# A change to a kernel

A Trainium2 kernel in raw Bass. Each change is traced through the code before it is run; then its result is given, and at the end why.

## The inputs

From the reference program:

~~~python
D_MODEL = 1024
BATCH = 1
SEQ = 256
DEPTH = 2
CHUNK = 64
N_MIXERS = 2
N_A_LAYERS = (DEPTH + 1) // 2
N_B_LAYERS = DEPTH // 2
EPS = 1e-6
RET_HEADS = 4
RET_QK_DIM = D_MODEL // RET_HEADS
RET_V_DIM = 2 * RET_QK_DIM
RET_V_WIDTH = RET_HEADS * RET_V_DIM
RET_IN_WIDTH = 2 * D_MODEL + 2 * RET_V_WIDTH
ROPE_BASE = 10000.0
SGU_BLOCK = 128
SGU_GROUPS = 8
SGU_FFN = 6 * D_MODEL
SGU_HALF = SGU_FFN // 2
SGU_GROUP_DIM = SGU_HALF // SGU_GROUPS
PEER_HEADS = 8
PEER_NKEYS = 128
PEER_EXPERTS = PEER_NKEYS * PEER_NKEYS
PEER_KEY_DIM = 256
PEER_HALF = PEER_KEY_DIM // 2
PEER_TOPK = 16
PEER_TOKEN_BLOCK = 128
DEPTH_2 = 1
MEM_LEN = 256
ATT_WIDTH = D_MODEL // 2
HEAD_DIM = 64
N_ATT_HEADS = ATT_WIDTH // HEAD_DIM
CONV_WIDTH = D_MODEL - ATT_WIDTH
CONV_K = 3
DILATED_PATTERNS = ((128, 1), (512, 4), (2048, 16))
N_MEM_HEADS = 4
MEM_HEAD_DIM = D_MODEL // N_MEM_HEADS
D_FF = 4 * D_MODEL
NORM_EPS = 1e-6
NEG_INF = -1e30
IN_COLS = 3 * ATT_WIDTH + 3 * CONV_WIDTH
def setup_inputs(seed=0):
    out = dict(first_inputs(seed))
    for name, value in second_inputs(seed + 1).items():
        if name != "x":
            out[name + "_2"] = value
    return out
def setup_inputs(seed=0):
    import zlib
    import numpy as np
    out = dict(_drawn_inputs(seed))
    spreads = {}
    factors = {'sgu_b_in': 4.619,
     'sgu_ln_g': 4.043,
     'sgu_ln_b': 7.774,
     'g_mix_2': 3.757,
     'g_attn_out_2': 8.0,
     'g_conv_out_2': 8.0,
     'g_xattn_2': 8.0,
     'g_mem_2': 8.0,
     'g_mlp_2': 4.993,
     'g_final_2': 2.736}
    for name, (base, spread) in spreads.items():
        noise = np.random.default_rng([zlib.crc32(name.encode()), seed]).standard_normal(out[name].shape)
        drawn = base * np.exp(spread * noise) if base else spread * noise
        out[name] = __import__('jax').numpy.asarray(drawn.astype(out[name].dtype))
    for name, factor in factors.items():
        out[name] = (out[name] * factor).astype(out[name].dtype)
    return out
~~~

## The kernel

This version passes the check below. Parts that the changes do not touch are left out, as marked.

~~~python
import collections
from contextlib import ExitStack
import numpy as np
import concourse.bass as bass
from concourse import mybir
F32 = mybir.dt.float32
F32R = mybir.dt.float32r
BF16 = mybir.dt.bfloat16
I32 = mybir.dt.int32
U32 = mybir.dt.uint32
ALU = mybir.AluOpType
ACT = mybir.ActivationFunctionType
AX_X = mybir.AxisListType.X
P = 128
D = 1024
S = 256
TT = S // P
KD = D // P
# ... lines 19 to 33 left out
HD = 64
# ... lines 35 to 40 left out
BK = 4
ROW_SLOTS = 8
DOTS = 16
DIAGS = 4
STEPS = 16
# ... lines 46 to 76 left out
def pick_slots():
    opened = 2 * [{0: (0, 1, 2, 3, 4, 6, 7), OPEN_AT: (5,)}]
    at, before, held = [], [], {}
# ... lines 80 to 91 left out
MODS = [(0, 1), (0, 0), (1, 0), (1, 1), (0, 2), (0, 3), (0, 4), (0, 5), (1, 2), (1, 3), (1, 4), (1, 5)]
# ... lines 93 to 96 left out
def ada_places():
    place, before, held = [], [], {}
# ... lines 99 to 141 left out
def two_blocks(nc, w, out):
    MATS = matrices(w)
    blocks, first_block_of = [], {}
# ... lines 145 to 149 left out
    SUM = sums_in_order()
# ... lines 151 to 166 left out
    with ExitStack() as ctx:
        def sb(name, shape, dt=F32):
            return ctx.enter_context(nc.sbuf_tensor(name, shape, dt))
        def sem(name):
            return ctx.enter_context(nc.semaphore(name))
# ... lines 172 to 199 left out
        hT_high, hT_low = at("hT_high", 0, KD, S, dt=F32R), at("hT_low", 2048, KD, S, dt=F32R)
        hT = (hT_high, hT_low)
        first_rows = [at(f"first{k}", (8192 + 2048 * k) if k < 7 else 2048, 2, D) for k in range(KD)]
# ... lines 203 to 205 left out
        r_qT, r_kT = at("r_qT", 4096, KD, S), at("r_kT", 6144, KD, S)
# ... lines 207 to 212 left out
        p_s, p_qT, p_keysT = at("p_s", 4096, TT, 2048), at("p_qT", 18432, 2, 4, S), at("p_keysT", 20480, 16, P)
# ... lines 214 to 235 left out
        m_kT = nc.alloc_sbuf_tensor_at("m_kT", [P, KD, S], F32, offset=mod_base + 8192)[:]
# ... lines 237 to 242 left out
        b_mT = (at("b_m_high", 12296, KD, S, dt=F32R), at("b_m_low", 14344, KD, S, dt=F32R))
# ... lines 244 to 246 left out
        n_qT, n_p, n_pT = at("n_qT", 6144, KD, S), at("n_p", 8192, 2, TT, S), at("n_pT", 9216, 2, TT, S)
        n_oT = (at("n_o_high", 10240, KD, S, dt=F32R), at("n_o_low", 12288, KD, S, dt=F32R))
        f_a = (at("f_a_high", 4096, 32, S, dt=F32R), at("f_a_low", 12288, 32, S, dt=F32R))
        f_t, f_out = at("f_t", 20480, 2, 4, S), at("f_out", 20480, TT, D)
        part, ss_last = ms, hp[1][:, 0:TT]
        final_gain, mix_gain, x_gain, f_gain, out_gain = gain[:, 0, :], mod[:, 1, 1, :], gain[:, 1, :], gain[:, 0, :], gain[:, 1, :]
        pair = [ctx.enter_context(nc.psum_tensor(f"pair{i}", [P, 2, 512], F32)) for i in range(3)]
        small = [ctx.enter_context(nc.psum_tensor(f"small{i}", [P, 512], F32)) for i in range(2)]
        w_in = [sem(f"w_in{i}") for i in range(R)]
        w_high, w_low = sem("w_high"), sem("w_low")
        t_high = sem("t_high")
        w_used = sem("w_used")
        sum_ready = sem("sum_ready")
        sum_taken = [sem(f"sum_taken{i}") for i in range(3)]
        small_ready = sem("small_ready")
        small_taken = [sem(f"small_taken{i}") for i in range(2)]
        x_in, c_in, cst_in, bias_in = sem("x_in"), sem("c_in"), sem("cst_in"), sem("bias_in")
# ... lines 264 to 269 stand in the diff
        first_in = [sem(f"first_in{k}") for k in range(KD)]
        first_bias_in, first_used = sem("first_bias_in"), sem("first_used")
        ada_in = {a: sem(f"ada_in_{a[0]}{a[1]}") for a in ada_rows}
        ada_used, bias_zero = sem("ada_used"), sem("bias_zero")
        mod_gain_in, mod_gain_used = sem("mod_gain_in"), sem("mod_gain_used")
        kv_ready, kv_taken, mem_gain_in = sem("kv_ready"), sem("kv_taken"), sem("mem_gain_in")
        rope_ang, rope_raw, rope_ready = sem("rope_ang"), sem("rope_raw"), sem("rope_ready")
        scores_ready = sem("scores_ready")
        y_sq, y_ms, y_root, yg_ready = sem("y_sq"), sem("y_ms"), sem("y_root"), sem("yg_ready")
        keys_in = sem("keys_in")
# ... lines 280 to 296 left out
            def did(ins, signal=step, value=None):
                if signal is step:
                    count[0] += 1
                    value = count[0]
                ins.then_inc(signal, 1)
                pending[signal.name] = (signal, value)
# ... lines 303 to 307 left out
        def wait_block_free(eng, old):
            if old in ends_sum:
                which, value = ends_sum[old]
                eng.wait_ge(kv_ready if which == "kv" else sum_ready, value)
            else:
                eng.wait_ge(w_used, old + 1 - sum(e <= old for e in ends_sum))
        def block_after(mat, n):
            return min(mat_ends[mat + (n,)][0] + 2, limit - 1)
        def taken_sum(name):
            i = SUM[name]
            return sum_taken[i % 3], i // 3 + 1
        def taken_small(name):
            i = SMALL[name]
            return small_taken[i % 2], i // 2 + 1
        def sum_of(name):
            return pair[SUM[name] % 3]
        def small_of(name):
            return small[SMALL[name] % 2]
        kv_pair = (SUM[("peer", 1, 1)] + 1) % 3
# ... lines 327 to 338 left out
        def load_ada(eng, j):
            (l, part), k, old = MODS[2 + j // KD], j % KD, ADA_BEFORE[j]
            if old is not None:
                eng.wait_ge(ada_used, old + (1 if old % KD == KD - 1 else 2))
            if j == 0:
                eng.wait_ge(first_used, KD)
            if ADA_AT[j] == ("arena", 21504) and j // KD == 9:
# ... lines 346 to 348 left out
            eng.dma_start(ada_rows[ADA_AT[j]], w["ada_w"][l, k * P:(k + 1) * P, part * D:(part + 1) * D]).then_inc(ada_landed[j][0], 16)
        def mod_of(v):
            l, part = MODS[v]
# ... lines 352 to 358 left out
        def wait_mod(eng, v):
            for half in range(2):
                eng.wait_ge(*taken_small(("mod", v, half)))
# ... lines 362 to 380 left out
        def _(pool):
            def load_gain(dst, row, signal):
                pool.dma_start(dst, bc(row.rearrange("(a d) -> a d", a=1), [P, D])).then_inc(signal, 16)
            def gathers(l):
                for s in range(TT * PICKS):
                    if s % TOPK == 0:
                        pool.wait_ge(idx_ready, l * UNITS + s // TOPK + 1)
                    if s == OPEN_AT:
                        pool.wait_ge(small_ready, SMALL[("scores", l, 3, TT - 1)] + 1)
# ... lines 390 to 405 left out
            def convolution():
# ... lines 407 to 419 left out
                pool.wait_ge(*taken_sum(("w_in", 3)))
# ... lines 421 to 425 left out
            def load_gain_and_bias(v):
                l, part = MODS[v]
# ... lines 428 to 432 left out
                if v > 2:
                    pool.wait_ge(ada_used, KD * (v - 3) + 1)
                if v == 8:
                    pool.wait_ge(bias_zero, 3)
                pool.dma_start(bias_row[0:1, :], w["ada_b"][l:l + 1, part * D:(part + 1) * D]).then_inc(bias_in, 16)
# ... lines 438 to 466 left out
        def _(pe):
            def open_sum(name):
                i = SUM[name]
                if i >= 3:
                    pe.wait_ge(sum_taken[i % 3], i // 3)
            def open_small(name):
                i = SMALL[name]
                if i >= 2:
                    pe.wait_ge(small_taken[i % 2], i // 2)
            def split(i):
                pe.wait_ge(w_low, i + 1)
                return ring_high[:, high_at[i]], ring_low[:, i % R]
            def tile_of(lhs, k, t):
                return lhs[:, t, k, :] if len(lhs.shape) == 4 else lhs[:, k, t * P:(t + 1) * P]
            def tile_product(acc, mat, n, step, kb, lhs, t, first, last):
                high, low = split(first_block_of[mat + (n,)] + step)
                for k in range(BK):
                    kk = kb * BK + k
                    a_high, a_low = tile_of(lhs[0], kk, t), tile_of(lhs[1], kk, t)
                    for j, (a, b) in enumerate(((a_high, high), (a_high, low), (a_low, high))):
                        mm = nc.tensor.matmul(acc[:, t, :], a, b[:, k, :], start=(first and k == 0 and j == 0),
                                              stop=(last and k == BK - 1 and j == 2))
                return mm
            def rows_product(name, mat, n, lhs, kt, before=None, apart=0):
# ... lines 491 to 495 left out
                for step in range(len(order) - apart):
                    if before:
                        before(order[step])
                    for t in range(TT):
                        mm = tile(step, t)
                    mm.then_inc(sum_ready if step == end else w_used, 1)
                for t in range(TT if apart else 0):
                    for step in range(len(order) - apart, len(order)):
                        if before and t == 0:
                            before(order[step])
                        mm = tile(step, t)
                        if t == TT - 1:
                            mm.then_inc(sum_ready if step == end else w_used, 1)
                    if t == 0:
                        mm.then_inc(half_ready, 1)
            def columns_product(name, mat, n, rhs, kt=KD, before=None, parts=None, during=None):
                parts = range(kt // BK) if parts is None else parts
                if 0 in parts:
                    open_sum(name)
                acc = sum_of(name)
                for kb in parts:
                    if before:
                        before(kb)
                    i = first_block_of[mat + (n,)] + kb
                    high, low = split(i)
                    for nt in range(4):
                        if during and kb == 0:
                            during(nt)
                        for k in range(BK):
                            kk = kb * BK + k
                            n_tile = slice(nt * P, (nt + 1) * P)
                            for j, (a, b) in enumerate(((high, rhs[0]), (high, rhs[1]), (low, rhs[0]))):
                                mm = nc.tensor.matmul(acc[:, nt // 2, nt % 2 * S:(nt % 2 + 1) * S], a[:, k, n_tile], b[:, kk, :],
                                                      start=(kk == 0 and nt % 2 == 0 and j == 0), stop=(kk == kt - 1 and j == 2),
                                                      skip_group_check=True)
                    mm.then_inc(sum_ready if kb == kt // BK - 1 else w_used, 1)
            def sum_mod(v):
                if v < 2:
                    pe.wait_ge(first_used, KD)
                    rows = first_rows[KD - 1][:, 1 - v, :]
                else:
                    pe.wait_ge(ada_used, (v - 1) * KD)
                    rows = summed(v)
                for half in range(2):
                    name = ("mod", v, half)
                    open_small(name)
                    nc.tensor.matmul(small_of(name)[:, :], ones[:], rows[:, half * 512:(half + 1) * 512],
                                     start=True, stop=True).then_inc(small_ready, 1)
# ... lines 544 to 548 left out
            def turn_group(n, h, t, g):
# ... lines 550 to 552 left out
                for k in range(4):
                    mm = nc.tensor.transpose(small_of(name)[:, k * P:(k + 1) * P],
                                             h[:, t, (4 * g + k) * P:(4 * g + k + 1) * P], ident[:])
                mm.then_inc(small_ready, 1)
            def turn_rows(n, h, tiles=range(TT)):
                for t in tiles:
                    if t == TT - 1:
                        keep_running(("hT", n, t, 0), FILL.get(n, 0))
                    for g in range(2):
                        turn_group(n, h, t, g)
            def first_tile(n, name, mat, c, step):
                if step == 0:
                    open_sum(name)
                    for g in range(2):
                        pe.wait_ge(*taken_small(("hT", n, 0, g)))
                tile_product(sum_of(name), mat, c, step, step, hT, 0, step == 0, step == 1)
            def second_tile(n, name, mat, c):
                for step in range(2):
                    pe.wait_ge(*taken_small(("hT", n, 1, step)))
                    tile_product(sum_of(name), mat, c, step, step, hT, 1, step == 0, step == 1).then_inc(sum_ready if step else w_used, 1)
            def turn_late(n, h):
                def do(nt):
                    if nt >= 2:
                        turn_group(n, h, nt - 2, 1)
                return do
            def parts_of_hT(n):
                def wait(kb):
                    for t in range(TT):
                        pe.wait_ge(*taken_small(("hT", n, t, kb)))
                return wait
            def wait_hT(n):
                for t in range(TT):
                    for g in range(2):
                        pe.wait_ge(*taken_small(("hT", n, t, g)))
            def retention():
                for c in range(4):
                    columns_product(("ret_in", c), ("ret_in",), c, hT, before=parts_of_hT(0))
                for c in range(4, 12):
                    if c in (6, 8, 10):
                        sum_mod(c // 2 - 1)
                    rows_product(("ret_in", c), ("ret_in",), c, hT, KD)
                sum_mod(5)
                for h in range(RET_HEADS):
                    name = ("ret_s", h)
                    pe.wait_ge(*taken_sum(("ret_in", h // 2)))
                    pe.wait_ge(*taken_sum(("ret_in", 2 + h // 2)))
                    pe.wait_ge(rope_ready, 4)
                    open_small(name)
                    sc = small_of(name)
                    for jt in range(TT):
                        o = sc[:, 0:S] if jt == 0 else sc[:, S:S + P]
                        for half in range(2):
                            mm = nc.tensor.matmul(o, r_kT[:, 2 * h + half, jt * P:(jt + 1) * P],
                                                  r_qT[:, 2 * h + half, jt * P:S], start=(half == 0), stop=(half == 1))
                    mm.then_inc(small_ready, 1)
                for h in range(RET_HEADS):
                    name = ("ret_y", h)
                    pe.wait_ge(scores_ready, h + 1)
                    pe.wait_ge(*taken_sum(("ret_in", 4 + h)))
                    open_sum(name)
                    acc = sum_of(name)
# ... lines 614 to 616 left out
                    nc.tensor.matmul(acc[:, 1, :], r_sT[:, h, S:S + P], vh[:, 1, :], start=False, stop=True)\
                        .then_inc(sum_ready, 1)
                    if h == RET_HEADS - 2:
                        keep_running(("ygT", 0), 5)
                def turn_head(h):
                    pe.wait_ge(yg_ready, h + 1)
                    for b in (2 * h, 2 * h + 1):
                        name = ("ygT", b)
                        open_small(name)
                        for q in range(4):
                            t, f = q % 2, 2 * b + q // 2
                            mm = nc.tensor.transpose(small_of(name)[:, q * P:(q + 1) * P], r_g[:, t, f * P:(f + 1) * P], ident[:])
                        mm.then_inc(small_ready, 1)
                def next_head(kb):
                    if kb + 1 < RET_HEADS:
                        turn_head(kb + 1)
                    for b in (2 * kb, 2 * kb + 1):
                        pe.wait_ge(*taken_small(("ygT", b)))
                turn_head(0)
                rows_product(("ret_out", 0), ("ret_out",), 0, r_ygT, 16, next_head)
                rows_product(("ret_out", 1), ("ret_out",), 1, r_ygT, 16, lambda kb: sum_mod(6 + kb // 2) if kb % 2 == 0 else None, apart=2)
# ... lines 638 to 643 stand in the diff
                    for t in range(TT):
                        name = ("scores", l, c, t)
                        open_small(name)
                        for q in range(4):
# ... lines 648 to 655 stand in the diff
                    if s in (2, 10, 18, 26):
                        part = (2, 10, 18, 26).index(s)
                        c = 2 + part // 2
                        columns_product(("query", l, c), ("query", l), c, hT, parts=(part % 2,))
                    if s in (16, 32):
                        scores(1 + s // 16)
                    if l == 1 and s == 36:
                        sum_mod(11)
                        turn_rows(6, m_h)
                    if s == TURN_AT:
# ... lines 666 to 679 left out
                for i in range(UNITS):
                    t, h = divmod(i, PEER_HEADS)
                    name = ("peer", l, t)
                    if h == 0:
                        open_sum(name)
                    acc = sum_of(name)
                    for k in range(h * TOPK, (h + 1) * TOPK):
# ... lines 687 to 691 left out
                        for half in range(2):
                            mm = nc.tensor.matmul(acc[:, half, :], p_diag[:, n % DIAGS, :], v[:, half * 512:(half + 1) * 512],
                                                  start=(k == 0), stop=(k == PICKS - 1))
                        mm.then_inc(uv_used, 1)
                    if h == PEER_HEADS - 1:
                        pe.wait_ge(uv_used, (l * TT + t + 1) * PICKS)
                        pe.sem_inc(sum_ready, 1)
            def memory_block(c, kb):
                if c == 0 and kb == 0:
                    wait_hT(6)
                    last = max(i for i in SUM.values() if i < SUM[("peer", 1, 0)] and i % 3 == kv_pair)
                    pe.wait_ge(sum_taken[kv_pair], last // 3 + 1)
                if c and kb == 0:
                    pe.wait_ge(kv_taken, c)
                acc = pair[kv_pair]
                high, low = split(first_block_of[("mem_kv", c)] + kb)
                for k in range(BK):
                    kk = kb * BK + k
                    if c < 2:
                        for nt in range(4):
                            n_tile = slice(nt * P, (nt + 1) * P)
                            for j, (a, b) in enumerate(((high, hT[0]), (high, hT[1]), (low, hT[0]))):
                                mm = nc.tensor.matmul(acc[:, nt // 2, nt % 2 * S:(nt % 2 + 1) * S], a[:, k, n_tile], b[:, kk, :],
                                                      start=(kk == 0 and nt % 2 == 0 and j == 0), stop=(kk == KD - 1 and j == 2),
                                                      skip_group_check=True)
                    else:
                        for t in range(TT):
                            a_high, a_low = tile_of(hT[0], kk, t), tile_of(hT[1], kk, t)
                            for j, (a, b) in enumerate(((a_high, high), (a_high, low), (a_low, high))):
                                mm = nc.tensor.matmul(acc[:, t, :], a, b[:, k, :], start=(kk == 0 and j == 0),
                                                      stop=(kk == KD - 1 and j == 2))
                mm.then_inc(kv_ready if kb == 1 else w_used, 1)
            def sgu():
                turn_rows(2, p_h, (1,))
                second_tile(2, ("sgu_v", 0), ("sgu_v",), 6)
                for c in range(1, 6):
                    rows_product(("sgu_v", c), ("sgu_v",), 6 + c, hT, KD)
                sum_mod(8)
                for c in range(6):
                    if c == 3:
                        sum_mod(9)
                    columns_product(("sgu_u", c), ("sgu_u",), c, hT)
                pe.wait_ge(v_ready, TT)
                pe.wait_ge(ws_zero, 1)
                def mix(b):
                    name = ("mixed", b)
                    open_small(name)
                    for q in range(2):
                        f = 2 * b + q
                        for t in range(TT):
                            mm = nc.tensor.matmul(small_of(name)[:, q * S + t * P:q * S + (t + 1) * P],
                                                  s_v[:, t, f * P:(f + 1) * P], s_wsT[:, f // (CU // GROUPS), :],
                                                  start=True, stop=True)
                    mm.then_inc(small_ready, 1)
                def mix_next(kb):
# ... lines 747 to 749 left out
                    pe.wait_ge(us_done, 2 * kb + 2)
# ... lines 751 to 754 left out
            def softmax_turned(tag, h, blocks_of):
                name = (tag + "T", h)
                open_small(name)
                for q, src in enumerate(blocks_of):
                    mm = nc.tensor.transpose(small_of(name)[:, q * P:(q + 1) * P], src, ident[:])
                mm.then_inc(small_ready, 1)
            def hybrid():
                turn_rows(5, b_h, (1,))
                second_tile(5, ("w_in", 2), ("w_in",), 2)
                def att_scores(h):
# ... lines 765 to 768 left out
                    for t in range(TT):
                        mm = nc.tensor.matmul(acc[:, t, 0:(t + 1) * P], b_qT[lo:lo + HD, h // 2, t * P:(t + 1) * P],
                                              b_kT[lo:lo + HD, h // 2, 0:(t + 1) * P], start=True, stop=True)
                    mm.then_inc(sum_ready, 1)
# ... lines 773 to 775 left out
                def att_out(h):
                    pe.wait_ge(*taken_small(("attT", h)))
# ... lines 778 to 783 left out
                    nc.tensor.matmul(o[:, HD:2 * HD], pT[:, 2 * P:3 * P], vh[:, 1, :], start=False, stop=True)\
                        .then_inc(small_ready, 1)
                columns_product(("w_in", 0), ("w_in",), 0, hT)
                columns_product(("w_in", 1), ("w_in",), 1, hT)
                for c in range(2):
                    pe.wait_ge(*taken_sum(("w_in", c)))
# ... lines 790 to 794 left out
                pe.wait_ge(*taken_sum(("w_in", 2)))
                for h in range(HEADS):
# ... lines 797 to 803 left out
                    if h == CONV_AT:
                        pe.wait_ge(sq_ready, 1)
                        open_small(("conv_sq",))
                        for q in range(4):
                            mm = nc.tensor.matmul(small_of(("conv_sq",))[:, 0:S], ones[:], b_sq[:, q, :], start=(q == 0), stop=(q == 3))
                        mm.then_inc(small_ready, 1)
                def halves(kb):
# ... lines 811 to 813 left out
                    for t in range(TT):
# ... lines 815 to 817 left out
                        for q in range(4):
                            mm = nc.tensor.transpose(small_of(name)[:, q * P:(q + 1) * P], b_att[:, t, q * P:(q + 1) * P], ident[:])
                        mm.then_inc(small_ready, 1)
                    for t in range(TT):
                        pe.wait_ge(*taken_small(("att_rows", t)))
# ... lines 823 to 828 left out
            def memory():
                def scores(h):
                    name = ("matt", h)
                    open_sum(name)
                    acc = sum_of(name)
                    for t in range(TT):
                        for e in range(2):
                            mm = nc.tensor.matmul(acc[:, t, 0:S], n_qT[:, 2 * h + e, t * P:(t + 1) * P],
                                                  m_kT[:, 2 * h + e, :], start=(e == 0), stop=(e == 1))
                    mm.then_inc(sum_ready, 1)
# ... lines 839 to 841 left out
                def attend(h):
                    pe.wait_ge(*taken_small(("mattT", h)))
                    name = ("matto", h)
                    open_small(name)
                    for e in range(2):
                        for m in range(2):
                            mm = nc.tensor.matmul(small_of(name)[:, e * S:(e + 1) * S],
                                                  m_v[:, m, h * S + e * P:h * S + (e + 1) * P], n_pT[:, h % 2, m, :],
                                                  start=(m == 0), stop=(m == 1))
                    mm.then_inc(small_ready, 1)
                def later_heads(kb):
# ... lines 853 to 858 left out
                    for h in (2, 3):
                        pe.wait_ge(*taken_small(("matto", h)))
                columns_product(("q_mem", 0), ("q_mem",), 0, hT, before=parts_of_hT(7), during=turn_late(7, b_h))
                pe.wait_ge(*taken_sum(("q_mem", 0)))
# ... lines 863 to 867 left out
                pe.wait_ge(*taken_sum(("q_mem", 1)))
# ... lines 869 to 872 left out
                for h in range(2):
                    pe.wait_ge(*taken_small(("matto", h)))
# ... lines 875 to 880 left out
            def mlp():
                for c in range(8):
                    columns_product(("up", c), ("up",), c, hT, before=parts_of_hT(8), during=None if c else turn_late(8, b_h))
                for c in range(2):
                    rows_product(("down", c), ("down",), c, f_a, 32, lambda kb: pe.wait_ge(a_low, kb + 1), apart=2 * c)
# ... lines 886 to 898 left out
        def _(dve):
# ... lines 900 to 903 left out
            def lows(upto):
                while split_blocks[0] <= upto:
                    i = split_blocks[0]
                    dve.wait_ge(w_high, i + 1)
                    did(V.tensor_tensor(ring_low[:, i % R], ring[:, i % R], ring_high[:, high_at[i]].bitcast(F32), ALU.subtract),
                        w_low, i + 1)
                    split_blocks[0] += 1
# ... lines 911 to 921 left out
            def adas(count):
                for j in range(ada_done[0], ada_done[0] + count):
# ... lines 924 to 930 left out
                    if k == KD - 1 and v > 2:
                        dve.wait_ge(small_ready, SMALL[("mod", v - 1, 1)] + 1)
# ... lines 933 to 940 left out
            def scale_row(v):
                scaled[0] += 1
                dve.wait_ge(mod_gain_in, 16 * scaled[0])
                for half in range(2):
                    name, part = ("mod", v, half), slice(half * 512, (half + 1) * 512)
                    dve.wait_ge(small_ready, SMALL[name] + 1)
# ... lines 947 to 984 left out
            def wait_tile(name, t):
                if t == 0:
                    dve.wait_ge(half_ready, {("ret_out", 1): 1, ("sgu_out", 1): 2, ("down", 1): 3}[name])
                else:
                    dve.wait_ge(sum_ready, SUM[name] + 1)
# ... lines 990 to 1003 left out
            def product_by_halves(n, name, g, scale):
                dve.wait_ge(sum_ready, SUM[name] + 1)
# ... lines 1006 to 1015 left out
            def add_product(name, c, tmp, gate=None):
                dve.wait_ge(sum_ready, SUM[name] + 1)
# ... lines 1018 to 1027 left out
            def first_modulations():
                dve.wait_ge(c_ready, 1)
                dve.wait_ge(first_bias_in, 16)
                for k in range(KD):
                    rows, before = [first_rows[i].rearrange("p a d -> p (a d)") if i >= 0 else first_bias.rearrange("p a d -> p (a d)") for i in (k, k - 1)]
# ... lines 1033 to 1065 left out
            def rotate(c):
                name = ("ret_in", c)
                dve.wait_ge(sum_ready, SUM[name] + 1)
                acc = sum_of(name)
# ... lines 1070 to 1079 left out
                did(V.tensor_tensor(d[:, :, 1, :], x1, sn, ALU.mult), *taken_sum(name))
# ... lines 1081 to 1084 left out
            def retention():
# ... lines 1086 to 1094 left out
                for h in range(RET_HEADS):
                    name = ("ret_s", h)
                    dve.wait_ge(small_ready, SMALL[name] + 1)
                    did(V.tensor_tensor(r_sT[:, h, :], small_of(name)[:, 0:384], r_decay[:, h, :], ALU.mult),
                        *taken_small(name))
# ... lines 1100 to 1102 left out
                def yg_low(h):
                    for b in (2 * h, 2 * h + 1):
                        name = ("ygT", b)
                        low_of(r_ygT[1][:, 2 * b:2 * b + 2, :].rearrange("p f t -> p (f t)"),
                               r_ygT[0][:, 2 * b:2 * b + 2, :].rearrange("p f t -> p (f t)"), small_of(name)[:, :], name)
                for h in range(RET_HEADS):
# ... lines 1109 to 1113 left out
                    dve.wait_ge(*taken_sum(("ret_in", 8 + h)))
                    name = ("ret_y", h)
                    for t in range(TT):
                        g = r_g[:, t, h * 512:(h + 1) * 512]
                        ins = V.scalar_tensor_tensor(out=g, in0=sum_of(name)[:, t, :], scalar=hs[:, 6 + t:7 + t], in1=g,
                                                     op0=ALU.mult, op1=ALU.mult)
                        did(ins, *(taken_sum(name) if t else (dve_step, None)))
# ... lines 1121 to 1126 left out
                first = first_block_of[("ret_out", 0)]
                lows_and_adas(first + 2, (2, 2, 2, 2))
                wait_mod(dve, MOD[0, 2])
                lows(block_after(("ret_out",), 0))
                add_product(("ret_out", 0), 0, r_tmp[:, :, :], mod[:, 0, 2, :])
                scale_row(MOD[0, 4])
                first_half_scaled(p_h, mod[:, 1, 1, :])
                lows(block_after(("ret_out",), 1))
                last_product_and_norm(1, ("ret_out", 1), r_tmp, mod[:, 0, 2, :], p_h, mod[:, 1, 1, :], mod[:, 1, 0, :], MOD[0, 3])
            def choose(l, i, step):
                t, h = divmod(i, PEER_HEADS)
                unit = l * UNITS + i
                sq = [P, TOPK, TOPK]
                cand = p_cand.rearrange("p a b -> p (a b)")
                rows = [p_s[:, t, h * 256 + p * P:h * 256 + (p + 1) * P] for p in range(2)]
# ... lines 1142 to 1148 stand in the diff
                    for p in range(2):
                        chose(V.max_index(p_pos[:, p, 0:8], p_top[:, p, 0:8], rows[p]))
                elif step == 2:
                    for p in range(2):
                        chose(V.match_replace(p_row[:, p, :], p_top[:, p, 0:8], rows[p], LOWEST))
                elif step == 3:
                    for p in range(2):
                        chose(V.max(p_top[:, p, 8:16], p_row[:, p, :]))
                elif step == 4:
                    for p in range(2):
# ... lines 1159 to 1192 left out
                    chose_before()
                    chose(V.tensor_tensor(p_idx[:, h * TOPK:(h + 1) * TOPK], p_ef, p_i[:, 1, :], ALU.add), idx_ready, unit + 1)
            def dot(l, s):
                dve.wait_ge(*landed[l, s])
                n = l * TT * PICKS + s
                u = uv_rows[SLOT[l][s]][:, 0, :]
                V.tensor_tensor_reduce(out=u, in0=u, in1=p_h[:, s // PICKS, :], scale=1.0, scalar=0.0, op0=ALU.mult, op1=ALU.add,
                                       accum_out=p_dot[:, n % DOTS:n % DOTS + 1]).then_inc(dot_ready, 1)
            def peer(l):
                n = 1 + 2 * l
# ... lines 1203 to 1213 stand in the diff
                    if l == 0 and i == WS_UNIT - 1:
                        dve.wait_ge(ws_in, 16)
                        did(V.memset(s_wsT[CHUNK:P, :, 0:CHUNK], 0.0), ws_zero, 1)
                    for k in range(TOPK):
                        dot(l, i * TOPK + k)
                        late = LEAD + 2
                        if i == 0 and k < STEPS // 2:
                            choose(l, 1, 2 * k)
                            choose(l, 1, 2 * k + 1)
                        if 0 < i < UNITS - 1 and k < late:
                            choose(l, i + 1, k + LEAD)
                        if i + 2 < UNITS and k >= late:
                            choose(l, i + 2, k - late)
                        s = i * TOPK + k
                        if s in (3, 9, 17):
                            lows(first + 5 + (3, 9, 17).index(s))
                        if s == 40:
                            if l == 1:
                                lows_hT(6)
                            lows(first + 9)
                        if k == late and l == 1 and KV_UNIT <= i < KV_UNIT + 8:
                            lows(kv_first + i - KV_UNIT + 2)
# ... lines 1236 to 1258 left out
            def final_rows_of(t):
                one = slice(t, t + 1)
# ... lines 1261 to 1268 left out
            def end_exit(l, t):
# ... lines 1270 to 1273 left out
                one = slice(t, t + 1)
# ... lines 1275 to 1281 left out
            def add_experts(l, t):
                name = ("peer", l, t)
                dve.wait_ge(sum_ready, SUM[name] + 1)
                did(V.tensor_tensor(p_tmp.rearrange("p (a b) -> p a b", b=512), sum_of(name)[:, :, :],
                                    mod[:, 1, 2, :].rearrange("p (a b) -> p a b", b=512), ALU.mult), *taken_sum(name))
# ... lines 1287 to 1289 left out
            def us_low(b):
                high = s_us[0][:, 2 * b:2 * b + 2, :].rearrange("p f (t i) -> p t f i", i=P)
                us = s_t[:, 4 + 2 * (b % 2):6 + 2 * (b % 2), :].rearrange("p f (t i) -> p t f i", i=P)
                low_of(s_us[1][:, :, 2 * b:2 * b + 2, :], high, us, signal=(us_done, b + 1))
            def sgu():
# ... lines 1295 to 1300 left out
                for c in range(6):
                    name = ("sgu_v", c)
                    lows_and_adas(first_block_of[("sgu_v", 6 + c)] + 2, (1, 1))
                    dve.wait_ge(sum_ready, SUM[name] + 1)
# ... lines 1305 to 1331 left out
                for b in range(CU // 2):
# ... lines 1333 to 1335 left out
                    dve.wait_ge(small_ready, SMALL[name] + 1)
# ... lines 1337 to 1343 left out
                    if b % 2 == 0:
                        dve.wait_ge(*taken_sum(("sgu_u", b // 2)))
# ... lines 1346 to 1361 left out
            def hybrid():
                def att_max(h):
                    name = ("att", h)
                    dve.wait_ge(sum_ready, SUM[name] + 1)
# ... lines 1366 to 1383 left out
                def att_step(h):
# ... lines 1385 to 1387 left out
                    dve.wait_ge(small_ready, SMALL[name] + 1)
# ... lines 1389 to 1405 left out
                dve.wait_ge(sum_ready, SUM[name] + 1)
                dve.wait_ge(*taken_sum(("w_in", 4)))
# ... lines 1408 to 1415 left out
                dve.wait_ge(small_ready, SMALL[name] + 1)
# ... lines 1417 to 1455 left out
            def memory():
# ... lines 1457 to 1464 left out
                def head_max(h):
                    name, hm = ("matt", h), hp[h % 2]
                    dve.wait_ge(sum_ready, SUM[name] + 1)
# ... lines 1468 to 1470 left out
                def head_probs(h):
                    name, hm = ("matt", h), hp[h % 2]
                    dve.wait_ge(e_ready, 2 * (HEADS + h + 1))
                    dve.sem_inc(taken_sum(name)[0], 1)
# ... lines 1475 to 1501 left out
            def mlp():
# ... lines 1503 to 1520 left out
                dve.wait_ge(sum_ready, SUM[("down", 0)] + 1)
# ... lines 1522 to 1553 left out
        def _(act):
            did, settle = own(act, act_step)
            A = nc.scalar
            split_blocks = [0]
            def highs(upto):
                while split_blocks[0] <= upto:
                    i = split_blocks[0]
                    if high_before[i] is not None:
                        wait_block_free(act, high_before[i])
                    act.wait_ge(w_in[i % R], 16 * (i // R + 1))
                    did(A.activation(ring_high[:, high_at[i]], ring[:, i % R], ACT.Copy), w_high, i + 1)
                    split_blocks[0] += 1
# ... lines 1566 to 1600 left out
            def final_tile_square(t):
                one = slice(t, t + 1)
                act.wait_ge(final_rows, t + 1)
                did(A.activation(junk[:], b_h[:, t, :], ACT.Square, accum_out=ss_last[:, one]), final_sq, t + 1)
            def final_tile_root(t):
                one = slice(t, t + 1)
                root_table()
                act.wait_ge(final_ms, t + 1)
                did(A.activation(root[:, one], ms[:, one], ACT.Sqrt, scale=1.0 / D, bias=eps[:, 0:1]), final_root, t + 1)
            def take_hT(n, groups=ALL):
                for t, g in groups:
                    name = ("hT", n, t, g)
                    act.wait_ge(small_ready, SMALL[name] + 1)
                    high_of(hT_high[:, 4 * g:4 * g + 4, t * P:(t + 1) * P],
                            small_of(name)[:, :].rearrange("p (k t) -> p k t", t=P))
            def take_small(name, dst, src):
                act.wait_ge(small_ready, SMALL[name] + 1)
                did(A.activation(dst, src, ACT.Copy), *taken_small(name))
            def take_sum(name, dst, func=ACT.Copy):
                act.wait_ge(sum_ready, SUM[name] + 1)
                did(A.activation(dst, sum_of(name)[:, :, :], func), *taken_sum(name))
            def columns(t):
                return t.rearrange("p (a b) t -> p a (b t)", b=2)
            def take_mod(v):
                for half in range(2):
                    name = ("mod", v, half)
                    take_small(name, mod_of(v)[:, half * 512:(half + 1) * 512], small_of(name)[:, :])
            def retention():
                for c in range(4):
                    highs(block_after(("ret_in",), c))
                    if c == 0:
                        act.wait_ge(rope_ang, 1)
                        did(A.activation(r_sin, r_ang, ACT.Sin), rope_raw, 1)
                        did(A.activation(r_cos, r_ang, ACT.Sin, scale=0.5), rope_raw, 2)
                        act.dma_start(r_decay, w["decay"].rearrange("h p i -> p h i")).then_inc(decay_in, 16)
                for c in range(4):
                    highs(block_after(("ret_in",), 4 + c))
# ... lines 1638 to 1641 left out
                for c in range(4):
                    highs(block_after(("ret_in",), 8 + c))
# ... lines 1644 to 1647 left out
                def yg_high(h):
                    for b in (2 * h, 2 * h + 1):
                        act.wait_ge(small_ready, SMALL[("ygT", b)] + 1)
                        high_of(r_ygT[0][:, 2 * b:2 * b + 2, :].rearrange("p f t -> p (f t)"), small_of(("ygT", b))[:, :])
                for h in range(RET_HEADS):
                    act.wait_ge(sum_ready, SUM[("ret_y", h)] + 1)
                    if h:
                        act.wait_ge(y_ms, h)
                    for t in range(TT):
                        did(A.activation(junk[:, 0:512], sum_of(("ret_y", h))[:, t, :], ACT.Square, accum_out=hs[:, t:t + 1]),
# ... lines 1658 to 1662 left out
                    did(A.activation(hs[:, 4:6], hs[:, 2:4], ACT.Sqrt), y_root, h + 1)
# ... lines 1664 to 1666 left out
                highs(block_after(("ret_out",), 0))
                first_half_root(1)
                highs(block_after(("ret_out",), 1))
                take_mod(7)
                load_keys(0)
                for t in range(TT):
                    last_half_root(1, t)
            def load_keys(l):
                act.dma_start(p_keysT, w["keys_turned"][l]).then_inc(keys_in, 16)
            def peer(l):
                n = 1 + 2 * l
                take_hT(n)
                def exponentials(i):
                    act.wait_ge(best_ready, l * UNITS + i + 1)
# ... lines 1681 to 1699 stand in the diff
                for i in range(UNITS):
                    if l == 1 and i in (5, 7, 9, 11):
                        c = (i - KV_UNIT) // 2 - 1
                        act.wait_ge(kv_ready, c + 1)
                        dst = columns(m_kT[:, 4 * c:4 * c + 4, :]) if c < 2 else m_v[:, :, (c - 2) * 512:(c - 1) * 512]
                        did(A.activation(dst, pair[kv_pair][:, :, :], ACT.Copy), kv_taken, c + 1)
                    if l == 1 and KV_UNIT <= i < KV_UNIT + 8:
                        highs(kv_first + i - KV_UNIT + 2)
                    for k in range(TOPK):
# ... lines 1709 to 1712 left out
                        did(A.activation(p_act[:, d:d + 1], p_dot[:, d:d + 1], ACT.Gelu_apprx_tanh))
                        settle()
                        did(A.activation(p_w[:, d:d + 1], p_act[:, d:d + 1], ACT.Copy, scale=p_gate[:, s % PICKS:s % PICKS + 1]))
# ... lines 1716 to 1718 left out
                        did(A.activation(p_diag[:, n % DIAGS, :], ident[:], ACT.Copy, scale=p_w[:, d:d + 1]), diag_ready, n + 1)
                        if k == (6 if i == 0 else 4) and i + 1 < UNITS:
                            exponentials(i + 1)
                        if s in (6, 14):
                            highs(first + 6 + s // 14)
                        if s in (13, 29):
                            take_query(2 + s // 29)
                        if s in (18, 34):
                            take_scores(2 + s // 34)
                        if s == 38:
# ... lines 1729 to 1731 left out
                            highs(first + 9)
# ... lines 1733 to 1746 left out
            def sgu():
                for c in range(6):
                    highs(block_after(("sgu_v",), 6 + c))
                    act.wait_ge(v_raw, c + 1)
                    vc = s_v[:, :, c * BN:(c + 1) * BN]
                    did(A.activation(vc, vc, ACT.Gelu_apprx_tanh), v_gelu, c + 1)
                take_mod(8)
                for c in range(6):
                    name = ("sgu_u", c)
                    highs(block_after(("sgu_u",), c))
                    if c == 3:
                        take_mod(9)
                    act.wait_ge(sum_ready, SUM[name] + 1)
                    if c == 3:
                        act.wait_ge(v_gained, TT)
                    for q in range(4):
                        f = 4 * c + q
                        did(A.activation(s_u[:, f, :], sum_of(name)[:, q // 2, q % 2 * S:(q % 2 + 1) * S], ACT.Gelu_apprx_tanh,
                                         bias=col[:, 8 + f:9 + f]), *((act_step, None) if q < 3 else taken_sum(name)))
                    settle()
                    if c == 0:
                        act.wait_ge(v_ms, 1)
                        did(A.activation(root[:], ms[:], ACT.Sqrt), v_root, 1)
                for b in range(CU // 2):
                    act.wait_ge(us_ready, b + 1)
                    high_of(s_us[0][:, 2 * b:2 * b + 2, :], s_t[:, 4 + 2 * (b % 2):6 + 2 * (b % 2), :])
                    if b >= 2 and b % 2 == 0:
                        highs(first_block_of[("sgu_out", 0)] + b // 2 + 1)
                highs(block_after(("sgu_out",), 0))
                highs(first_block_of[("sgu_out", 1)] + 5)
# ... lines 1777 to 1781 left out
            def hybrid():
                def exponentials(h):
                    act.wait_ge(smax_ready, h + 1)
                    for t, (a, b) in enumerate(((0, P), (P, 384))):
                        sm = b_sm[:, h % 2, a:b]
                        did(A.activation(sm, sm, ACT.Exp, bias=hp[h % 2][:, 2 + t:3 + t], scale=HD ** -0.5), e_ready, 2 * h + t + 1)
# ... lines 1788 to 1809 left out
                for t in range(TT):
                    act.wait_ge(small_ready, SMALL[("att_rows", t)] + 1)
# ... lines 1812 to 1814 left out
            def memory():
# ... lines 1816 to 1818 left out
                def exponentials(h):
                    act.wait_ge(smax_ready, HEADS + h + 1)
                    if h >= 2:
                        act.wait_ge(*taken_small(("mattT", h - 2)))
                    for t in range(TT):
                        did(A.activation(n_p[:, h % 2, t, :], sum_of(("matt", h))[:, t, 0:S], ACT.Exp, bias=hp[h % 2][:, 2 + t:3 + t],
                                         scale=rstd[:, t:t + 1], accum_out=hp[h % 2][:, 4 + t:5 + t]), e_ready, 2 * (HEADS + h) + t + 1)
                def turned_and_out(h):
                    for g in (h, h + 1):
                        take_small(("mattT", g), n_pT[:, g % 2, :, :].rearrange("p m t -> p (m t)"), small_of(("mattT", g))[:, :])
                    for g in (h, h + 1):
                        act.wait_ge(small_ready, SMALL[("matto", g)] + 1)
# ... lines 1831 to 1844 left out
            def mlp():
                take_hT(8, ((0, 1), (1, 1)))
                for c in range(8):
# ... lines 1848 to 1854 left out
                    act.wait_ge(sum_ready, SUM[name] + 1)
# ... lines 1856 to 1933 left out
~~~

## The check

Each version is built for the chip and then run in the instruction-level simulator with its race detector on. The run must end, and the outputs must be finite and agree with the reference within bounds. A version can fail by a data race, a semaphore race, a deadlock, NaN or inf, wrong values, a read of memory that it has not written, or a refusal by the build. The simulator fills memory that was never written with NaN and refuses most reads of bytes that still belong to an earlier tile. The race detector takes semaphore waits and drains, with what follows from them, as order. Queue order serves between TensorE's matmuls and transposes, except in the row-tile case below; on another engine it does not order a compute instruction's write after an earlier compute instruction's read, whatever the distance. It also counts as data races, when nothing orders them, two engines on one PSUM bank and 32-partition quadrant, reads included; two matmuls from different row tiles of one tiling mode into one bank and quadrant; and two Pool instructions in which different Q7 cores both read or both write the same 16 partitions, the cores being counted from each operand's start partition. A wait on an engine's compute instruction covers its earlier compute instructions. Most reads of SBUF or PSUM bytes last written under another tensor's name are refused, padding included.

## Change 1, to the kernel above

~~~diff
--- before.py
+++ after.py
@@ -264,6 +264,7 @@
         rope_in, decay_in = sem("rope_in"), sem("decay_in")
         gain_in = [sem("gain_in0"), sem("gain_in1")]
         mix_gain_in, half_ready, x_half = sem("mix_gain_in"), sem("half_ready"), sem("x_half")
+        head_ready, head_taken = sem("head_ready"), sem("head_taken")
         final_rows, final_sq, final_ms, final_root = sem("final_rows"), sem("final_sq"), sem("final_ms"), sem("final_root")
         c_ready, ones_ready = sem("c_ready"), sem("ones_ready")
         x_ready, root_ready, h_ready = sem("x_ready"), sem("root_ready"), sem("h_ready")
@@ -638,6 +639,35 @@
             def peer(l):
                 n = 1 + 2 * l
                 turn_rows(n, p_h)
+                def head_product(l, head):
+                    name, mat = ("query", l, 0), ("query", l)
+                    if head == 0:
+                        open_sum(name)
+                    for kb in range(2):
+                        for t in range(TT):
+                            pe.wait_ge(*taken_small(("hT", n, t, kb)))
+                        high, low = split(first_block_of[mat + (0,)] + kb)
+                        for nt in (2 * head, 2 * head + 1):
+                            for k in range(BK):
+                                kk = kb * BK + k
+                                n_tile = slice(nt * P, (nt + 1) * P)
+                                for j, (a, b) in enumerate(((high, hT[0]), (high, hT[1]), (low, hT[0]))):
+                                    mm = nc.tensor.matmul(sum_of(name)[:, head, nt % 2 * S:(nt % 2 + 1) * S], a[:, k, n_tile], b[:, kk, :],
+                                                          start=(kk == 0 and nt % 2 == 0 and j == 0), stop=(kk == KD - 1 and j == 2),
+                                                          skip_group_check=True)
+                        if head and kb == 0:
+                            mm.then_inc(w_used, 1)
+                    mm.then_inc(sum_ready if head else head_ready, 1)
+                def head_scores(l, head):
+                    pe.wait_ge(keys_in, 16 * (l + 1))
+                    pe.wait_ge(head_taken, l + 1) if head == 0 else pe.wait_ge(*taken_sum(("query", l, 0)))
+                    name = ("scores", l, 0, head)
+                    open_small(name)
+                    for q in range(4):
+                        t, part = divmod(q, 2)
+                        mm = nc.tensor.matmul(small_of(name)[:, q * P:(q + 1) * P], p_qT[:, 0, 2 * head + part, t * P:(t + 1) * P],
+                                              p_keysT[:, 2 * head + part, :], start=True, stop=True)
+                    mm.then_inc(small_ready, 1)
                 def scores(c):
                     pe.wait_ge(keys_in, 16 * (l + 1))
                     pe.wait_ge(*taken_sum(("query", l, c)))
@@ -648,8 +678,10 @@
                             mm = nc.tensor.matmul(small_of(name)[:, q * P:(q + 1) * P], p_qT[:, c % 2, q, t * P:(t + 1) * P],
                                                   p_keysT[:, 4 * c + q, :], start=True, stop=True)
                         mm.then_inc(small_ready, 1)
-                columns_product(("query", l, 0), ("query", l), 0, hT, before=parts_of_hT(n))
-                scores(0)
+                head_product(l, 0)
+                head_scores(l, 0)
+                head_product(l, 1)
+                head_scores(l, 1)
                 columns_product(("query", l, 1), ("query", l), 1, hT)
                 scores(1)
                 def between(s):
@@ -1142,7 +1174,7 @@
                 eqs = [p_eq[:, p, :].rearrange("p (a b) -> p a b", b=TOPK) for p in range(2)]
                 chose_before()
                 if step == 0:
-                    dve.wait_ge(*taken_small(("scores", l, h // 2, t)))
+                    dve.wait_ge(*taken_small(("scores", l, h // 2, t if h > 1 else h)))
                     for p in range(2):
                         chose(V.max(p_top[:, p, 0:8], rows[p]))
                 elif step == 1:
@@ -1203,11 +1235,11 @@
                 lows_hT(n)
                 first = query_first[l]
                 lows(first + 2)
+                for step in range(STEPS):
+                    choose(l, 0, step)
+                lows(first + 3)
                 if l == 1:
                     norm(6, m_h, m_h, m_row_gain)
-                lows(first + 3)
-                for step in range(STEPS):
-                    choose(l, 0, step)
                 lows(first + 4)
                 settle()
                 for i in range(UNITS):
@@ -1681,19 +1713,27 @@
                     did(A.activation(p_e, p_d, ACT.Exp), exp_ready, l * UNITS + i + 1)
                 def take_query(c):
                     take_sum(("query", l, c), columns(p_qT[:, c % 2]))
+                def take_head_scores(head):
+                    name = ("scores", l, 0, head)
+                    take_small(name, p_s[:, :, head * S:(head + 1) * S], small_of(name)[:, :].rearrange("p (t k) -> p t k", t=TT))
                 def take_scores(c):
                     for t in range(TT):
                         name = ("scores", l, c, t)
                         take_small(name, p_s[:, t, c * 512:(c + 1) * 512], small_of(name)[:, :])
                 first = query_first[l]
                 highs(first + 2)
+                act.wait_ge(head_ready, l + 1)
+                did(A.activation(p_qT[:, 0, 0:2, :].rearrange("p a t -> p (a t)"), sum_of(("query", l, 0))[:, 0, :], ACT.Copy), head_taken, l + 1)
+                take_head_scores(0)
+                act.wait_ge(sum_ready, SUM[("query", l, 0)] + 1)
+                did(A.activation(p_qT[:, 0, 2:4, :].rearrange("p a t -> p (a t)"), sum_of(("query", l, 0))[:, 1, :], ACT.Copy),
+                    *taken_sum(("query", l, 0)))
+                take_head_scores(1)
+                highs(first + 3)
+                exponentials(0)
                 if l == 1:
                     norm_root(6, m_h)
-                take_query(0)
-                highs(first + 3)
-                take_scores(0)
                 highs(first + 4)
-                exponentials(0)
                 take_query(1)
                 take_scores(1)
                 highs(first + 5)
~~~

### Trace

1. Hunks in order.
 - New semaphores `head_ready`, `head_taken`.
 - PE `head_product` and `head_scores`: one PSUM bank of `sum_of(("query", l, 0))` per head, one `small` tile per head, reading `p_qT[:, 0, ...]` and `p_keysT`.
 - PE's call sequence becomes product 0, scores 0, product 1, scores 1.
 - DVE `choose` waits by head for h ≤ 1.
 - DVE order: unit 0's `choose` now precedes `lows(first + 3)` and `norm(6, ...)`.
 - ACT: two half copies into `p_qT`, `take_head_scores`, and `exponentials(0)` ahead of `norm_root(6, m_h)`.

2. Are the indices right? Head 0 covers nt 0 and 1, head 1 covers nt 2 and 3; `sum_of(name)[:, head, ...]` equals the old `nt // 2`. For head 1, part 1, t = 1: q = 3, p_qT plane 3, keys plane 3, small columns 384..511. `take_head_scores(1)` maps these through "(t k)" with k = 256 to p_s[:, 1, 256 + 128..511]. `choose` reads rows at `h * 256 + p * P`, hence 384..511 for h = 1, p = 1. The values land where they are read.

3. Accumulation flags. Head 0 runs kb 0 (nt 0, nt 1), then kb 1, all in bank 0. `start` holds at kk = 0, nt 0, j = 0 only. The Trainium skill's PSUM page says such a write clears the bits of the bank over the written quadrants; nt 1 then finds clear bits and overwrites. Head 1 does the same in bank 1 at nt 2. No sum is lost.

4. Can ACT collide with PE on a bank? ACT reads bank 0 after `act.wait_ge(head_ready, l + 1)`; PE then writes bank 1 only. ACT reads bank 1 after `SUM[...] + 1`. `taken_sum` rises once, on the later ACT copy, covering the first copy as well. The banks differ, so there is no conflict.

5. Small tiles. PE still opens ("scores", l, 0, 0), then ("scores", l, 0, 1), in the old order with one `small_ready` each. ACT raises each `taken_small` once. Unit 8 (t = 1, h = 0) waits on head 0's tile, whose copy wrote both t; unit 9 waits on head 1's. For h = 2, the key is `("scores", l, 1, t)` as before. The counts agree.

6. Block counts. The old product gave one `w_used` for kb 0 and one `sum_ready` for kb 1. The new one gives `w_used` under `if head and kb == 0`, then `sum_ready` at the end of head 1. The totals match, but the release of block `first` now comes only in head 1. What stands before that release on PE? `head_scores(l, 0)`, with `pe.wait_ge(head_taken, l + 1)`.

7. What stands before `head_taken` on ACT? `highs(first + 2)`, still the line ahead of `act.wait_ge(head_ready, l + 1)`. `highs` runs `wait_block_free(act, high_before[i])` before it may overwrite a high slot. Block `first` is query block 0, so the question is whether `high_before[first + 2]` is `first`.

8. R, the size of `ring_high` and the table `high_before` are on lines left out. Printed schedules bear on the distance. In sgu ACT, b = 2 allows `first + 2`, b = 4 `first + 3`, b = 10 `first + 6`. PE's kb 0 needs `us_done` 2 (b 0, 1), kb 1 needs 4, kb 4 needs 10. Each allowed block is thus exactly two past a block that PE can have finished by then.

9. The peer loop agrees. PE uses `first + 4` at s = 2 and ACT makes `first + 6` at s = 6. PE uses `first + 5` at s = 10 and ACT makes `first + 7` at s = 14. `first + 9` waits for s = 38, after `first + 7` at s = 26. The stop at `first + 9`, while `first_tile` holds the two following blocks, also fits two high slots. This is inference from spacing, not from the table itself.

10. One line pulls the other way: `highs(block_after(("ret_out",), 1))` asks for its end plus 2 before the last norm's roots, a pattern that would cost overlap with two slots. It does not contradict two slots for correctness, as PE reaches that end without needing ACT's later work.

11. With distance two, run l = 0. ACT sits in `highs(first + 2)` until `w_used` counts block `first`. PE finishes head 0, raises `head_ready`, then sits at `head_taken` = 1. ACT would raise `head_taken` only after `highs(first + 2)`. PE would raise `w_used` only in `head_product(l, 1)`. Neither can move; DVE sits in `lows(first + 2)` for `w_high`. In the old code PE's `columns_product` released `first` after kb 0 without any ACT step, so the same `highs(first + 2)` could end.

12. Remaining places. `highs(first + 3)` now follows ACT's wait on query 0's `sum_ready`, so either older block it might need is released. `exponentials(0)` precedes `norm_root(6)` on ACT and `choose` precedes `norm(6)` on DVE, so those two orders agree. For l = 1, gathers for unit 0 can start before `norm(6)`. The place of `m_row_gain` is left out, so overlap with gather slots cannot be settled.

13. Legality: ACT reads fp32 PSUM and writes SBUF; the score operands are the old tensors. The two new semaphores are each raised by one engine and waited on by the other, once per l.

14. Weighing: values, banks and counts hold. The delayed release of block `first` behind an ACT step that itself appears to wait for that block is a cycle on every schedule if the high ring spans two blocks, as the spacing suggests. The possible gather overlap ranks below it. The forecast is a deadlock in the first peer block; the main doubt is the unseen ring size, as a third slot would let the version pass.

Verdict before the run: it deadlocks (chance of passing: 36 in 100).

### Result

The version deadlocked.

~~~text
DeadlockException: Deadlock detected!
simulate(): machine quiescent with 17 timeline(s) still parked — deadlock:
  core 0 I-11229: parked on SemWait { wait: SyncWait { sync_type: semaphore, id: 104, ant_name: Some("w_high"), wait_mode: sem_ge_imm, wait_value: Some(35), wait_reg: None }, receive_overhead_ns: 7 }
  core 0 I-15370: parked on SemWait { wait: SyncWait { sync_type: semaphore, id: 107, ant_name: Some("w_used"), wait_mode: sem_ge_imm, wait_value: Some(19), wait_reg: None }, receive_overhead_ns: 4 }
  core 0 I-245: parked on SemWait { wait: SyncWait { sync_type: semaphore, id: 107, ant_name: Some("w_used"), wait_mode: sem_ge_imm, wait_value: Some(19), wait_reg: None }, receive_overhead_ns: 0 }
[cut]
~~~

## Trying a fix

Steps 6, 7 and 11 found it. `w_high` 35 is DVE's wait for block 34; `w_used` 19 is 33 less 14 ended sums, so block 32, query 0's first. The rest is cut. ACT must serve `head_ready` before `highs(first + 2)`; blocks through `first + 1` suffice for head 0.

~~~diff
--- before.py
+++ after.py
@@ -1722,8 +1722,9 @@
                         take_small(name, p_s[:, t, c * 512:(c + 1) * 512], small_of(name)[:, :])
                 first = query_first[l]
-                highs(first + 2)
+                highs(first + 1)
                 act.wait_ge(head_ready, l + 1)
                 did(A.activation(p_qT[:, 0, 0:2, :].rearrange("p a t -> p (a t)"), sum_of(("query", l, 0))[:, 0, :], ACT.Copy), head_taken, l + 1)
                 take_head_scores(0)
+                highs(first + 2)
                 act.wait_ge(sum_ready, SUM[("query", l, 0)] + 1)
                 did(A.activation(p_qT[:, 0, 2:4, :].rearrange("p a t -> p (a t)"), sum_of(("query", l, 0))[:, 1, :], ACT.Copy),
~~~

ACT now raises `head_taken` and empties score tile 0 before waiting for block `first`. PE can then run head 1's first half and raise `w_used`, which frees `highs(first + 2)` and DVE's `lows(first + 2)`. Totals are unchanged, and `highs(first + 1)` only asks for blocks head 0 needs. The remaining risk is the unseen storage behind `norm(6)` and the earlier gathers of the second peer block. A pass is likelier than not. Chance of passing: 77 in 100.

The patched version passed the check.

The patch cures the fault: ACT serves `head_ready` before it waits for the block that PE frees in head 1. The patched version passed in the simulator and was not run on a chip. DVE's `lows(first + 2)` still stands before unit 0's `choose`, so that work waits for head 1's first half. The low parts of blocks `first` and `first + 1`, which PE's head 0 needs, have to be made ahead of `choose`.

## Why change 1 failed

A wait must not stand in an engine's queue before the step that its own release needs; code and message together give this rule. In the passing kernel `columns_product` released the first query block after kb 0 and needed no ACT step that stands behind the early `highs` call, which protected that call. These are ordinary semaphore waits, so a chip would hang too (not run).

The trace in hindsight. Step 11 decided it, with steps 6 and 7. Its words "without any ACT step" hold for the steps behind `highs(first + 2)`; kb 0 did need ACT's copies of `hT` and the high part of its block, which stand ahead of that wait. Steps 8 and 9 inferred a two-slot high ring from spacing, as `high_before` is left out, and the result settles the distance here. Had block 31 been awaited, the wait would have been on `sum_ready`, because that block ends a sum. Step 14's third-slot doubt falls with it. The gather overlap that step 12 left open is a question for the patched version as well. The simulator met no fault there, but the place of `m_row_gain` is left out, so the printed code does not settle it.

To carry over. When a product is split so that a consumer on another engine works between its halves, find which releases move behind that consumer. Then check that no earlier wait on one of them stands ahead of the consumer's step in its queue, or ahead of a step that the consumer waits for in another engine's queue.
